# Retimed attention pipeline (softmax normalisation, convolution steps, cover-tile quarters) and channel-vector loads moved to another DMA queue

A Trainium2 kernel in raw Bass, reviewed for correctness before it was run.

## The reference

~~~python
import jax, jax.numpy as jnp
from jax import lax
import numpy as np
D_MODEL = 1024
BATCH = 1
SEQ = 1024
DEPTH = 1
N_Q_HEADS = 16
N_KV_HEADS = 4
HEAD_DIM = 64
ROT_DIM = HEAD_DIM // 4
ROPE_THETA = 500000.0
WINDOW = 128
BLOCK = 128
CONV_DIM = D_MODEL
CONV_WIDTH = 31
D_FF = 4 * D_MODEL
N_BRANCH = 2
EPS = 1e-6
Q_W = N_Q_HEADS * HEAD_DIM
KV_W = N_KV_HEADS * HEAD_DIM
GATE_W = N_BRANCH * D_MODEL
IN_W = Q_W + 2 * KV_W + 2 * CONV_DIM + GATE_W
kernel_name = "hybrid_swa_sink_conformer_conv_gated_block"
def _rmsnorm(x, g):
    xf = x.astype(jnp.float32)
    y = xf * lax.rsqrt(jnp.mean(xf * xf, axis=-1, keepdims=True) + EPS)
    return (y * g.astype(jnp.float32)).astype(x.dtype)
def _layernorm(x, g, b):
    xf = x.astype(jnp.float32)
    mu = jnp.mean(xf, axis=-1, keepdims=True)
    var = jnp.mean(jnp.square(xf - mu), axis=-1, keepdims=True)
    y = (xf - mu) * lax.rsqrt(var + EPS)
    return (y * g.astype(jnp.float32) + b.astype(jnp.float32)).astype(x.dtype)
def _partial_rope(t, positions):
    half = ROT_DIM // 2
    inv_freq = 1.0 / (jnp.float32(ROPE_THETA) ** (jnp.arange(0, ROT_DIM, 2, dtype=jnp.float32) / ROT_DIM))
    ang = positions.astype(jnp.float32)[:, None] * inv_freq[None, :]
    cos = jnp.cos(ang)[None, :, None, :]
    sin = jnp.sin(ang)[None, :, None, :]
    tr = t[..., :ROT_DIM].astype(jnp.float32)
    t1, t2 = tr[..., :half], tr[..., half:]
    rot = jnp.concatenate([t1 * cos - t2 * sin, t2 * cos + t1 * sin], axis=-1)
    return jnp.concatenate([rot.astype(t.dtype), t[..., ROT_DIM:]], axis=-1)
def _band(t):
    b, s, h, d = t.shape
    tb = t.reshape(b, s // BLOCK, BLOCK, h, d)
    prev = jnp.pad(tb[:, :-1], ((0, 0), (1, 0), (0, 0), (0, 0), (0, 0)))
    return jnp.concatenate([prev, tb], axis=2)
def _sliding_window_sink_attention(q, k, v, sinks):
    b, s, _, d = q.shape
    nb = s // BLOCK
    grp = N_Q_HEADS // N_KV_HEADS
    qb = q.reshape(b, nb, BLOCK, N_KV_HEADS, grp, d)
    kb = _band(k)
    vb = _band(v)
    scores = jnp.einsum("bnqkgd,bnskd->bnkgqs", qb, kb).astype(jnp.float32) * (HEAD_DIM ** -0.5)
    i = jnp.arange(BLOCK)[:, None]
    j = jnp.arange(2 * BLOCK)[None, :]
    rel = i + BLOCK - j
    kpos = jnp.arange(nb)[:, None, None] * BLOCK - BLOCK + j[None]
    valid = (rel >= 0) & (rel < WINDOW) & (kpos >= 0)
    scores = jnp.where(valid[None, :, None, None], scores, -jnp.inf)
    sink = jnp.broadcast_to(
        sinks.astype(jnp.float32).reshape(N_KV_HEADS, grp)[None, None, :, :, None, None],
        scores.shape[:-1] + (1,))
    probs = jax.nn.softmax(jnp.concatenate([scores, sink], axis=-1), axis=-1)[..., :-1]
    out = jnp.einsum("bnkgqs,bnskd->bnqkgd", probs.astype(v.dtype), vb)
    return out.reshape(b, s, N_Q_HEADS * d)
def _conformer_conv(u, conv_w, conv_b, norm_g, norm_b, w_conv_out):
    a, gt = jnp.split(u, 2, axis=-1)
    glu = a * jax.nn.sigmoid(gt)
    y = lax.conv_general_dilated(
        glu, conv_w[:, None, :].astype(glu.dtype), window_strides=(1,),
        padding=[(CONV_WIDTH - 1, 0)], dimension_numbers=("NWC", "WIO", "NWC"),
        feature_group_count=CONV_DIM) + conv_b
    y = jax.nn.silu(_layernorm(y, norm_g, norm_b))
    return y @ w_conv_out
def setup_inputs(seed: int = 0) -> dict:
    key = jax.random.key(seed)
    ks = jax.random.split(key, 20)
    f32 = jnp.float32
    n = lambda k, shape, scale: jax.random.normal(k, shape, f32) * scale
    L = DEPTH
    return {
        "x": n(ks[0], (BATCH, SEQ, D_MODEL), 1.0),
        "norm1_g": 1.0 + n(ks[1], (L, D_MODEL), 0.02),
        "w_in": n(ks[2], (L, D_MODEL, IN_W), D_MODEL ** -0.5),
        "gate_b": n(ks[3], (L, GATE_W), 0.02),
        "q_norm_g": 1.0 + n(ks[4], (L, HEAD_DIM), 0.02),
        "k_norm_g": 1.0 + n(ks[5], (L, HEAD_DIM), 0.02),
        "sinks": n(ks[6], (L, N_Q_HEADS), 0.5),
        "w_attn_out": n(ks[7], (L, Q_W, D_MODEL), Q_W ** -0.5),
        "conv_w": n(ks[8], (L, CONV_WIDTH, CONV_DIM), CONV_WIDTH ** -0.5),
        "conv_b": n(ks[9], (L, CONV_DIM), 0.02),
        "conv_norm_g": 1.0 + n(ks[10], (L, CONV_DIM), 0.02),
        "conv_norm_b": n(ks[11], (L, CONV_DIM), 0.02),
        "w_conv_out": n(ks[12], (L, CONV_DIM, D_MODEL), CONV_DIM ** -0.5),
        "w_out": n(ks[13], (L, D_MODEL, D_MODEL), D_MODEL ** -0.5),
        "norm2_g": 1.0 + n(ks[14], (L, D_MODEL), 0.02),
        "w_up": n(ks[15], (L, D_MODEL, D_FF), D_MODEL ** -0.5),
        "w_down": n(ks[16], (L, D_FF, D_MODEL), D_FF ** -0.5),
    }
def reference(x, norm1_g, w_in, gate_b, q_norm_g, k_norm_g, sinks, w_attn_out,
              conv_w, conv_b, conv_norm_g, conv_norm_b, w_conv_out, w_out,
              norm2_g, w_up, w_down):
    b, s, _ = x.shape
    positions = jnp.arange(s, dtype=jnp.int32)
    splits = np.cumsum([Q_W, KV_W, KV_W, 2 * CONV_DIM]).tolist()
    for l in range(DEPTH):
        h = _rmsnorm(x, norm1_g[l])
        proj = h @ w_in[l]
        q, k, v, conv_in, gate_logits = jnp.split(proj, splits, axis=-1)
        q = q.reshape(b, s, N_Q_HEADS, HEAD_DIM)
        k = k.reshape(b, s, N_KV_HEADS, HEAD_DIM)
        v = v.reshape(b, s, N_KV_HEADS, HEAD_DIM)
        q = _partial_rope(_rmsnorm(q, q_norm_g[l]), positions)
        k = _partial_rope(_rmsnorm(k, k_norm_g[l]), positions)
        y_attn = _sliding_window_sink_attention(q, k, v, sinks[l]) @ w_attn_out[l]
        y_conv = _conformer_conv(conv_in, conv_w[l], conv_b[l], conv_norm_g[l],
                                 conv_norm_b[l], w_conv_out[l])
        gates = jax.nn.sigmoid(gate_logits + gate_b[l]).reshape(b, s, N_BRANCH, D_MODEL)
        merged = gates[:, :, 0] * y_attn + gates[:, :, 1] * y_conv
        x = x + merged @ w_out[l]
        hn = _rmsnorm(x, norm2_g[l])
        x = x + jnp.square(jax.nn.relu(hn @ w_up[l])) @ w_down[l]
    return x
_drawn_inputs = setup_inputs
def setup_inputs(seed=0):
    import zlib
    import numpy as np
    out = dict(_drawn_inputs(seed))
    spreads = {}
    factors = {'norm1_g': 6.23,
     'gate_b': 8.0,
     'q_norm_g': 8.0,
     'k_norm_g': 8.0,
     'sinks': 200.0,
     'conv_b': 15.528,
     'conv_norm_g': 79.833,
     'conv_norm_b': 76.433,
     'norm2_g': 8.784}
    for name, (base, spread) in spreads.items():
        noise = np.random.default_rng([zlib.crc32(name.encode()), seed]).standard_normal(out[name].shape)
        drawn = base * np.exp(spread * noise) if base else spread * noise
        out[name] = __import__('jax').numpy.asarray(drawn.astype(out[name].dtype))
    for name, factor in factors.items():
        out[name] = (out[name] * factor).astype(out[name].dtype)
    return out
~~~

## The kernel before

This version passed the check below.

Parts that the change does not touch are left out, as marked.

~~~python
from contextlib import ExitStack
import numpy as np
import concourse.bass as bass
from concourse import mybir
F32 = mybir.dt.float32
F32R = mybir.dt.float32r
ALU = mybir.AluOpType
ACT = mybir.ActivationFunctionType
AX = mybir.AxisListType
P = 128
D = 1024
S = 1024
KC = D // P
TT = S // P
HN = 512
N_Q, N_KV, HD = 16, 4, 64
GRP = N_Q // N_KV
ROT = HD // 4
HALF = ROT // 2
THETA = 500000.0
Q_W = N_Q * HD
KV_W = N_KV * HD
TAPS = 31
PAD = TAPS - 1
FF = 4 * D
EPS = 1e-6
COL_A = Q_W + 2 * KV_W
COL_G = COL_A + D
COL_GATE = COL_A + 2 * D
COL_GATE2 = COL_GATE + D
SLOTS = 4
FFG = 256
NFG = FF // FFG
NEG = -1e30
MIDDLE = ([("g", 0), ("a", 0), ("g", 1)] + [("a", 1), ("g", 2), ("a", 2), ("A", 0), ("g", 3)]
          + [("a", 3), ("A", 1), ("A", 2), ("A", 3), ("A", 4), ("g", 4), ("a", 4), ("A", 5), ("A", 6), ("A", 7)]
          + [("g", 5), ("a", 5), ("Y", 0), ("Y", 1), ("g", 6), ("a", 6), ("Y", 2), ("Y", 3), ("Y", 4)]
          + [("g", 7), ("a", 7), ("Y", 5), ("Y", 6), ("Y", 7)] + [("B", f) for f in range(8)])
N_QKV, N_COVER, N_ATT, N_YB, N_OUT, N_MLP = 12, 3, 5, 8, 8, 4 * NFG
T_MID = N_QKV
T_ATT = T_MID + N_COVER
T_LATE = T_ATT + N_ATT
T_YB = T_MID + len(MIDDLE)
T_GB = T_YB - KC
T_OUT = T_YB + N_YB
T_MLP = T_OUT + N_OUT
N_TILES = T_MLP + N_MLP
NG = TT * N_KV
def bank_pair(kind, f):
    i = MIDDLE.index((kind, f))
    if kind == "g" or N_COVER <= i < N_COVER + N_ATT:
        return 0
    if kind == "a":
        return 4 if i < N_COVER else 2
    return 4 + 2 * (sum(k in "AYB" for k, _ in MIDDLE[N_COVER + N_ATT:i]) % 2)
def transposed_bank(i):
    return i if i < KC else 4 + i % 4
CSTEPS = 2 * TAPS
CONV_SPANS = [(0, 10), (10, 21), (21, NG)]
EARLY = len(CONV_SPANS)
def quarters_done(G):
    if G < 17:
        return (G + 1) * 12 // 17
    return 12 + (G - 16) * (4 * N_ATT - 12) // (NG + 2 - 16)
def group_after(tile):
    return 1 + next(G for G in range(NG + 3) if quarters_done(G) >= 4 * tile + 4)
V_N1, V_GA, V_GB, V_CB, V_CG, V_CNB, V_N2 = 0, 8, 16, 24, 32, 40, 48
N_VEC = 56
class Count:
    def __init__(self, engine, sem):
        self.engine, self.sem, self.n = engine, sem, 0
    def add(self, instruction):
        instruction.then_inc(self.sem, 1)
        self.n = self.n + 1
        return self.n
    def wait(self, n=None):
        self.engine.wait_ge(self.sem, self.n if n is None else n)
def rope_tables():
    power = np.power(np.float32(THETA), np.arange(0, ROT, 2, dtype=np.float32) / np.float32(ROT))
    angle = np.arange(S, dtype=np.float32)[:, None] * (np.float32(1.0) / power.astype(np.float32))[None, :]
    return np.cos(angle).astype(np.float32), np.sin(angle).astype(np.float32)
def hybrid_block(nc, x, norm1_g, w_in, gate_b, q_norm_g, k_norm_g, sinks, w_attn_out, conv_w, conv_b,
                 conv_norm_g, conv_norm_b, w_conv_out, w_out, norm2_g, w_up, w_down, cos_t, sin_t, out):
    x_tiles = x[0].rearrange("(t p) d -> t p d", p=P)
    out_tiles = out[0].rearrange("(t p) d -> t p d", p=P)
    base = 16896
    KB = 1024
    with ExitStack() as ctx:
        def sb(name, kb, shape, dt=F32):
            return nc.alloc_sbuf_tensor_at(name, shape, dt, offset=base + int(kb * KB))
        def sem(name):
            return ctx.enter_context(nc.semaphore(name))
        h_hi = sb("h_hi", 0, [P, KC, S], F32R)
        h_lo = sb("h_lo", 32, [P, KC, S], F32R)
        ma = sb("ma", 0, [P, KC, S])
        m_hi = sb("m_hi", 32, [P, KC, S], F32R)
        hn_hi = sb("hn_hi", 0, [P, KC, S], F32R)
        hn_lo = sb("hn_lo", 32, [P, KC, S], F32R)
        x_tok = sb("x_tok", 64, [P, TT, D])
        q_tok = sb("q_tok", 64, [P, TT, Q_W])
        o_raw = sb("o_raw", 64, [P, TT, KC, P])
        o_lo = sb("o_lo", 64, [P, TT, KC, P], F32R)
        y = sb("y", 64, [P, KC, S])
        c_lo = sb("c_lo", 64, [P, KC, S], F32R)
        x2 = sb("x2", 64, [P, TT, D])
        kv_tok = sb("kv_tok", 96, [P, TT, 2 * KV_W])
        cos_sb = sb("cos_sb", 112, [P, TT, HALF])
        sin_sb = sb("sin_sb", 112.25, [P, TT, HALF])
        gq = sb("gq", 112.5, [P, HD])
        gk = sb("gk", 112.75, [P, HD])
        ga = sb("ga", 96, [P, KC, S])
        c_hi = sb("c_hi", 96, [P, KC, S], F32R)
        xr = sb("xr", 96, [P, TT, D])
        GLU_W = PAD + S
        glu_kb = GLU_W * 4 / KB
        y_early = [sb(f"y_early{c}", at, [P, S]) for c, at in enumerate((121.25, 100, 104))]
        glu_early = [sb(f"glu_early{c}", at, [P, GLU_W]) for c, at in enumerate((113, 117.125, 108))]
        a_hi = [sb(f"a_hi{i}", 96 + 16 * i, [P, 2, S], F32R) for i in range(2)]
        a_lo = [sb(f"a_lo{i}", 104 + 16 * i, [P, 2, S], F32R) for i in range(2)]
# ... lines 120 to 123 left out
        cw_rows = sb("cw_rows", 164, [32, D])
        vec_rows = sb("vec_rows", 168, [N_VEC, P])
        k_t = sb("k_t", 160, [P, 2, S])
        v_sb = sb("v_sb", 168, [P, TT, KV_W])
# ... lines 128 to 158 left out
        y_dram = nc.dram_tensor("y_spilled", (KC, P, S), F32).ap()
        ma_dram = nc.dram_tensor("ma_spilled", (KC, P, S), F32).ap()
        def glu_of(c):
            return glu_early[c] if c < EARLY else glu_late
        def y_of(c):
            return y_early[c] if c < EARLY else y_late[c % 2]
        ps = ctx.enter_context(nc.psum_tensor("ps", [P, 8, HN], F32))
        def bank(b, n=1):
            return ps[:, b:b + n, :].rearrange("p b n -> p (b n)")
        s_x = [sem(f"x_landed{t}") for t in range(TT)]
        s_vecs = sem("channel_vectors_landed")
        s_cwin = sem("conv_taps_landed")
        s_small = sem("small_inputs_landed")
# ... lines 172 to 219 left out
        s_glu = sem("glu_ready")
        s_cv = sem("conv_steps")
        s_sp = [sem(f"y_spilled{c}") for c in range(KC)]
        s_masp = sem("attn_merged_spilled")
        s_mal = sem("attn_merged_reloaded")
        s_yin = [sem(f"y_reloaded{c}") for c in range(KC)]
        s_ysum = sem("y_summed")
        s_gbl = sem("gate_b_logits")
        s_gb = sem("gate_b_ready")
        s_mean = sem("mean_ready")
        s_yc = sem("centred")
        s_ysq = sem("centred_squares")
        s_ysu = sem("squares_added")
        s_vsum = sem("variance_summed")
        s_var = sem("variance_ready")
        s_std = sem("std_ready")
        s_z = sem("ln_scaled")
        s_sw = sem("ln_sigmoid")
        s_c = sem("conv_out_ready")
        s_chi = sem("c_hi_ready")
        s_clo = sem("c_ready")
        s_yb = sem("y_conv")
        s_mb = sem("y_conv_read")
        s_ms2 = sem("merged")
        s_mhi = sem("m_hi_ready")
        s_m = sem("m_ready")
        s_x2in = sem("x_reloaded")
        s_xa = sem("residual_added")
        s_op = sem("out_partial")
        s_os = sem("out_summed")
        s_x2ss = sem("x2_squares_summed")
        s_x2ms = sem("x2_mean_square")
        s_x2rt = sem("x2_root")
        s_x2d = sem("x2_diagonals")
        s_x2T = sem("x2_transposed")
        s_hnhi = sem("hn_hi_ready")
        s_hn = sem("hn_ready")
        s_up = sem("up_done")
        s_relu = sem("relu_done")
        s_rsq = sem("relu_squared")
        s_ahi = sem("a_hi_ready")
        s_a = sem("a_ready")
        s_dn = sem("down_partial")
        s_ds = sem("down_summed")
        s_out = sem("output_stored")
        block = ctx.enter_context(nc.Block())
        def column_tile(w, c0):
            return w.rearrange("(k p) n -> p k n", p=P)[:, :, bass.ds(c0, P)]
        def row_tile(w, k0, c0):
            return w[bass.ds(k0, 2 * P), bass.ds(c0, HN)].rearrange("(k p) n -> p k n", p=P)
        @block.sync
        def _(sp):
            def load(n, slot, src, wait=True):
                if wait:
                    sp.wait_ge(s_begun, n - SLOTS + 2)
                k = src.shape[1]
                sp.dma_start(w_raw[slot][:, :].rearrange("p (k n) -> p k n", k=k), src).then_inc(s_landed[slot], 16)
            for t in range(TT):
                if t == TT // 2:
                    load(0, 0, row_tile(w_in[0], 0, 0), wait=False)
                sp.dma_start(x_tok[:, t, :], x_tiles[t]).then_inc(s_x[t], 16)
            sp.dma_start(gq[:, :], q_norm_g.partition_broadcast(P)).then_inc(s_small, 16)
            sp.dma_start(gk[:, :], k_norm_g.partition_broadcast(P)).then_inc(s_small, 16)
            sp.dma_start(sink[:, :], sinks.partition_broadcast(P)).then_inc(s_small, 16)
            sp.dma_start(cos_sb[:, :, :], cos_t.rearrange("(t p) h -> p t h", p=P)).then_inc(s_small, 16)
            sp.dma_start(sin_sb[:, :, :], sin_t.rearrange("(t p) h -> p t h", p=P)).then_inc(s_small, 16)
            for g, c0 in enumerate((0, HN, Q_W)):
                for kp in range(0 if g else 1, 4):
                    load(4 * g + kp, kp, row_tile(w_in[0], 2 * P * kp, c0), wait=g > 0)
            for i, (kind, f) in enumerate(MIDDLE):
                n = T_MID + i
                if n == T_GB + 3 or n == T_GB + 4:
                    sp.wait_ge(s_begun, T_GB + 1)
                    for c in range(KC - 1) if n == T_GB + 3 else [KC - 1]:
                        sp.wait_ge(s_sp[c], 16)
                        sp.dma_start(y[:, c, :], y_dram[c]).then_inc(s_yin[c], 16)
                w, c0 = {"g": (w_in, COL_G), "a": (w_in, COL_A), "A": (w_in, COL_GATE), "B": (w_in, COL_GATE2),
                         "Y": (w_attn_out, 0)}[kind]
                load(n, n % SLOTS, column_tile(w[0], c0 + f * P))
            for f in range(N_YB):
                n = T_YB + f
                if f == 3:
                    sp.wait_ge(s_begun, T_YB + 1)
                    sp.wait_ge(s_masp, 16 * KC)
                    for c in range(KC):
                        sp.dma_start(ma[:, c, :], ma_dram[c]).then_inc(s_mal, 16)
                load(n, n % SLOTS, column_tile(w_conv_out[0], f * P))
            for j in range(N_OUT):
                n = T_OUT + j
                if j == 3:
                    sp.wait_ge(s_begun, T_OUT + 1)
                    for t in range(TT):
                        sp.dma_start(xr[:, t, :], x_tiles[t]).then_inc(s_x2in, 16)
                load(n, n % SLOTS, row_tile(w_out[0], 2 * P * (j % 4), (j // 4) * HN))
            for s in range(2):
                load(T_MLP + s, s, column_tile(w_up[0], s * P))
            with sp.Fori(0, NFG - 1) as g:
                for s in range(2):
                    load(T_MLP + 2 + 4 * g + s, 2 + s, column_tile(w_up[0], (2 * g + 2 + s) * P))
                for s in range(2):
                    load(T_MLP + 4 + 4 * g + s, s, row_tile(w_down[0], g * FFG, s * HN))
            for s in range(2):
                load(N_TILES - 2 + s, 2 + s, row_tile(w_down[0], FF - FFG, s * HN))
            for t in range(TT):
                sp.wait_ge(s_ds, 16 * (NFG - 1) + 8 + t + 1)
                sp.dma_start(out_tiles[t], x2[:, t, :]).then_inc(s_out, 16)
            sp.wait_ge(s_out, 16 * TT)
        @block.gpsimd
        def _(pool):
            pool.memset(cw_rows[:, :], 0.0).then_inc(s_cwzero, 1)
            for r, v in ((V_N1, norm1_g[0]), (V_GA, gate_b[0]), (V_CB, conv_b[0]),
                         (V_CG, conv_norm_g[0]), (V_CNB, conv_norm_b[0]), (V_N2, norm2_g[0])):
                n = v.shape[0] // P
                pool.dma_start(vec_rows[r:r + n, :], v.rearrange("(r c) -> r c", c=P)).then_inc(s_vecs, 16)
            pool.memset(ident[:, :], 0.0).then_inc(s_ident, 1)
            pool.memset(mean_w[:, :], 1.0 / D).then_inc(s_ident, 1)
            pool.memset(mask[:, :], 0.0).then_inc(s_ident, 1)
            pool.wait_ge(s_ident, 3)
            pool.affine_select(out=ident[:, :], in_=ident[:, :], compare_op=ALU.not_equal, fill=1.0,
                               base=0, pattern=[[-1, P]], channel_multiplier=1).then_inc(s_ident, 1)
            pool.affine_select(out=mask[:, 0:P], in_=mask[:, 0:P], compare_op=ALU.is_gt, fill=NEG,
                               base=0, pattern=[[1, P]], channel_multiplier=-1).then_inc(s_ident, 1)
            pool.affine_select(out=mask[:, P:2 * P], in_=mask[:, P:2 * P], compare_op=ALU.is_ge, fill=NEG,
                               base=0, pattern=[[-1, P]], channel_multiplier=1).then_inc(s_ident, 1)
            def split(i, s):
                pool.wait_ge(s_landed[s], 16 * i + 16)
                pool.sem_inc(s_seen, 1)
                pool.tensor_copy(w_hi[s][:, :], w_raw[s][:, :]).then_inc(s_hi, 1)
                pool.wait_ge(s_hi, SLOTS * i + s + 1)
                pool.tensor_tensor(w_lo[s][:, :], w_raw[s][:, :], w_hi[s][:, :].bitcast(F32),
                                   ALU.subtract).then_inc(s_split, 1)
            with pool.Fori(0, N_TILES // SLOTS) as i:
                for s in range(SLOTS):
                    split(i, s)
        @block.tensor
        def _(pe):
            def column_product(n, slot, b, rhs_hi, rhs_lo, ks=range(KC), chunk_ready=None):
                pe.wait_ge(s_split, n + 1)
                wh = w_hi[slot][:, :].rearrange("p (k m) -> p k m", k=KC)
                wl = w_lo[slot][:, :].rearrange("p (k m) -> p k m", k=KC)
                for k in ks:
                    first, last = k == 0, k == KC - 1
                    if chunk_ready:
                        pe.wait_ge(*chunk_ready(k))
                    for h in range(2):
                        o = ps[:, b + h, :]
                        mm = pe.matmul(o, wh[:, k, :], rhs_hi(k, h), start=first, stop=False)
                        if first and h == 0:
                            mm.then_inc(s_begun, 1)
                        pe.matmul(o, wh[:, k, :], rhs_lo(k, h), start=False, stop=False)
                    for h in range(2):
                        o = ps[:, b + h, :]
                        mm = pe.matmul(o, wl[:, k, :], rhs_hi(k, h), start=False, stop=last)
                return mm
            def row_product(b, lhs_hi, lhs_lo, slot, begins):
                wh = w_hi[slot][:, :].rearrange("p (k n) -> p k n", k=2)
                wl = w_lo[slot][:, :].rearrange("p (k n) -> p k n", k=2)
                for k in range(2):
                    mm = pe.matmul(ps[:, b, :], lhs_hi(k), wh[:, k, :], start=k == 0, stop=False)
                    if begins and k == 0:
                        mm.then_inc(s_begun, 1)
                    pe.matmul(ps[:, b, :], lhs_hi(k), wl[:, k, :], start=False, stop=False)
                    mm = pe.matmul(ps[:, b, :], lhs_lo(k), wh[:, k, :], start=False, stop=k == 1)
                return mm
            def halves(a):
                return lambda k, h: a[:, k, h * HN:(h + 1) * HN]
            pe.wait_ge(s_ident, 4)
            pe.wait_ge(s_vecs, 16 * 6)
            pe.wait_ge(s_cwin, 16)
            pe.transpose(ps[:, 7, 0:N_VEC], vec_rows[:, :], ident[0:N_VEC, 0:N_VEC])
            for c in range(KC):
                mm = pe.transpose(ps[:, 6, 32 * c:32 * c + 32], cw_rows[:, c * P:(c + 1) * P], ident[0:32, 0:32])
# ... lines 392 to 501 left out
            middle_tile(2, 3)
            for G in range(NG + 3):
                if G < NG:
                    if G:
                        scores(G)
                    if G % 4 == 2 and G + 2 < NG:
                        q_unit((G + 2) // 2)
                    if G % 4 == 3 and G + 1 < NG:
                        q_unit((G + 1) // 2 + 1)
                for q in range(quarters_done(G - 1) if G else 0, quarters_done(G)):
                    middle_tile(N_COVER + q // 4, q % 4)
                if G >= 3:
                    mix_values(G - 3)
                if 2 <= G < NG + 2:
                    turn_probs(G - 2)
            pe.wait_ge(s_mx, NG)
            pe.wait_ge(s_pTr, NG)
            pe.wait_ge(s_oe, NG)
            for i in range(N_COVER + N_ATT, len(MIDDLE) - KC):
                if MIDDLE[i] == ("Y", 0):
                    pe.wait_ge(s_o, TT)
# ... lines 523 to 592 left out
        def _(act):
# ... lines 594 to 608 left out
            def h_high(i):
                half, c = i // KC, i % KC
                act.wait_ge(s_xT, i + 1)
                act.activation(h_hi[:, c, half * HN:(half + 1) * HN], ps[:, transposed_bank(i), :], ACT.Copy,
                               scale=vec[:, V_N1 + c:V_N1 + c + 1]).then_inc(s_hhi, 1)
            for t in range(4):
                x_squares(t)
# ... lines 616 to 644 left out
                    act.wait_ge(s_cv, CSTEPS * c)
                act.activation(glu_of(c)[:, PAD:PAD + S], bank(0, 2), ACT.Sigmoid).then_inc(s_cs, 1)
            def store_gate_a(f):
                act.wait_ge(s_ga, f + 1)
                act.activation(ga[:, f, :], bank(bank_pair("A", f), 2), ACT.Sigmoid, bias=vec[:, V_GA + f:V_GA + f + 1]).then_inc(s_gas, 1)
            def store_gate_b(f):
                act.wait_ge(s_gbl, f + 1)
                act.activation(gb[:, f, :], bank(bank_pair("B", f), 2), ACT.Sigmoid, bias=vec[:, V_GB + f:V_GB + f + 1]).then_inc(s_gb, 1)
            conv_gate(0)
            for i, b in enumerate((6, 7, 2, 3)):
                act.wait_ge(s_kT, i + 1)
                act.activation(k_t[:, i // 2, (i % 2) * HN:(i % 2 + 1) * HN], ps[:, b, :], ACT.Copy).then_inc(s_kTr, 1)
            def q_store(u):
                act.wait_ge(s_qT, u + 1)
                if u >= 2:
                    act.wait_ge(s_sc, 2 * (u - 1))
                act.activation(q_t[u % 2][:, :], ps[:, 3, :], ACT.Copy).then_inc(s_qTr, 1)
            def exps(G):
                i = G % 3
                lo = P if G < N_KV else 0
                act.wait_ge(s_mx, G + 1)
                for j in range(GRP):
                    pr = probs[i][:, j, lo:]
                    act.activation(pr, pr, ACT.Exp, bias=minus_top[:, i, j:j + 1], accum_out=total[:, i, j:j + 1])
                act.activation(sink_term[:, i, :], sink_term[:, i, :], ACT.Exp).then_inc(s_exp, 1)
            def normalise(G):
                i, lo = G % 3, P if G < N_KV else 0
                act.wait_ge(s_rl, G + 1)
                for j in range(GRP):
                    pr = probs[i][:, j, lo:]
                    ins = act.activation(pr, pr, ACT.Copy, scale=total[:, i, j:j + 1])
                ins.then_inc(s_pn, 1)
            def store_o(G):
                b, kv = G // N_KV, G % N_KV
                act.wait_ge(s_pv, G + 1)
                r0 = 64 * (kv % 2)
                for r in range(2):
                    src = ps[r0:r0 + 64, 2, :].rearrange("p (jj s n) -> p jj s n", jj=2, s=2)[:, :, r, :]
                    ins = act.activation(o_raw[64 * r:64 * r + 64, b, 2 * kv:2 * kv + 2, :], src, ACT.Copy)
                ins.then_inc(s_oe, 1)
            def pt_store(G):
                lo = 1 if G < N_KV else 0
                act.wait_ge(s_pT, G + 1)
                if G >= 2:
                    act.wait_ge(s_pv, G - 1)
                act.activation(pt[G % 2][:, lo:, :], ps[:, 6 + lo:8, :], ACT.Copy).then_inc(s_pTr, 1)
            q_store(0)
            q_store(1)
            conv_gate(1)
            for G in range(NG + 3):
                if G == group_after(1):
                    conv_gate(2)
                if G == group_after(3):
                    act.wait_ge(s_v, 1)
                    store_gate_a(0)
                if 1 <= G <= NG:
                    normalise(G - 1)
                if G < NG:
                    if G % 4 == 2 and G + 2 < NG:
                        q_store((G + 2) // 2)
                    if G % 4 == 3 and G + 1 < NG:
                        q_store((G + 1) // 2 + 1)
                    exps(G)
                if G >= 3:
                    store_o(G - 3)
                if 2 <= G < NG + 2:
                    pt_store(G - 2)
            def spill_y(c):
                act.wait_ge(s_cv, CSTEPS * c + CSTEPS)
                act.dma_start(y_dram[c], y_of(c)[:, :]).then_inc(s_sp[c], 16)
            def spill_ma(f):
                act.wait_ge(s_ma, f + 1)
                act.dma_start(ma_dram[f], ga[:, f, :]).then_inc(s_masp, 16)
            act.wait_ge(s_oe, NG)
            for t in range(TT):
                act.activation(o_hi[:, t, :, :], o_raw[:, t, :, :], ACT.Copy).then_inc(s_ohi, 1)
            for c in range(EARLY):
                spill_y(c)
            conv_gate(EARLY)
            for kind, f in MIDDLE[N_COVER + N_ATT:-KC]:
                if kind == "g":
                    if f > EARLY:
                        spill_y(f - 1)
                    conv_gate(f)
                if kind == "A":
                    if f == 1:
                        for c in range(EARLY):
                            act.wait_ge(s_sp[c], 16)
                    store_gate_a(f)
                if kind == "Y":
                    spill_ma(f)
            store_gate_b(0)
            spill_y(KC - 1)
            store_gate_b(1)
            for c in range(KC):
                act.wait_ge(s_yc, c + 1)
                if c >= 3:
                    act.wait_ge(s_ysu, c - 2)
                sq = y_sum if c == 0 else sq_y[c % 2]
                act.activation(sq[:, :], y[:, c, :], ACT.Square).then_inc(s_ysq, 1)
            for f in (2, 3):
                store_gate_b(f)
            act.wait_ge(s_var, 1)
            act.activation(ln_rs[:, :], ln_rs[:, :], ACT.Sqrt).then_inc(s_std, 1)
            def c_store(c):
                act.wait_ge(s_c, c + 1)
                if c == 0:
                    act.wait_ge(s_masp, 16 * KC)
                act.activation(c_hi[:, c, :], y[:, c, :], ACT.Copy).then_inc(s_chi, 1)
            for c in range(KC):
                act.wait_ge(s_z, c + 1)
                if c >= 2:
                    act.wait_ge(s_c, c - 1)
                act.activation(sig[c % 2][:, :], y[:, c, :], ACT.Sigmoid,
                               bias=vec[:, V_CNB + c:V_CNB + c + 1]).then_inc(s_sw, 1)
                if c:
                    c_store(c - 1)
                if c in (2, 5):
                    f = 4 if c == 2 else 5
# ... lines 764 to 779 left out
            def hn_high(i):
                half, c = i // KC, i % KC
                act.wait_ge(s_x2T, i + 1)
                act.activation(hn_hi[:, c, half * HN:(half + 1) * HN], ps[:, transposed_bank(i), :], ACT.Copy,
                               scale=vec[:, V_N2 + c:V_N2 + c + 1]).then_inc(s_hnhi, 1)
            for t in range(4):
                x2_squares(t)
# ... lines 787 to 812 left out
        def _(dve):
# ... lines 814 to 839 left out
            for i in range(KC):
                lo_part(i, h_lo, V_N1, h_hi, s_hhi, s_h)
            mean_square(1, s_xss, s_xms)
            diagonals(1, s_xrt, s_xd)
# ... lines 844 to 857 left out
            def head_steps(i, tok, c0, heads, gain):
# ... lines 859 to 879 left out
                def rotate():
# ... lines 881 to 888 left out
                    dve.tensor_tensor(t2, r[2], r[3], ALU.add).then_inc(s_qk, 1)
                return [sums, norm, gains, rotate]
            q_steps = [head_steps(g, q_tok, g * HN, 8, gq) for g in range(2)]
            k_steps = head_steps(2, kv_tok, 0, N_KV, gk)
            for g in range(3):
                pieces = [[], q_steps[0], q_steps[1]][g]
                for kp in range(4):
                    for t in range(TT):
                        if g == 0 and kp == 0 and t == 4:
                            for i in range(KC, 2 * KC):
                                lo_part(i, h_lo, V_N1, h_hi, s_hhi, s_h)
                        qkv_sum(32 * g + 8 * kp + t)
                    if pieces:
# ... lines 902 to 904 left out
            def make_glu(c):
                dve.wait_ge(s_ca, c + 1)
                dve.wait_ge(s_cs, c + 1)
                g = glu_of(c)[:, PAD:PAD + S]
                dve.tensor_tensor(g, bank(bank_pair("a", c), 2), g, ALU.mult).then_inc(s_glu, 1)
            def conv_steps(c, first, last):
                g, y_c = glu_of(c), y_of(c)
                for o in range(first, min(last, CSTEPS)):
                    j, c0 = o // 2, o % 2 * HN
                    acc, src = y_c[:, c0:c0 + HN], g[:, c0 + j:c0 + j + HN]
                    if o == 0:
                        dve.wait_ge(s_glu, c + 1)
                        if c >= EARLY + 2:
                            dve.wait_ge(s_sp[c - 2], 16)
                    if j == 0:
                        ins = dve.tensor_scalar(acc, src, cw[:, c, 0:1], vec[:, V_CB + c:V_CB + c + 1], ALU.mult, ALU.add)
                    else:
                        dve.wait_ge(s_cv, CSTEPS * c + o - 1)
                        ins = dve.scalar_tensor_tensor(out=acc, in0=src, scalar=cw[:, c, j:j + 1], in1=acc,
                                                       op0=ALU.mult, op1=ALU.add)
                    ins.then_inc(s_cv, 1)
            dve.memset(glu_early[0][:, 0:PAD], 0.0)
            step(dve.memset(glu_early[1][:, 0:PAD], 0.0))
            make_glu(0)
            def mask_scores(G):
                b, kv, i = G // N_KV, G % N_KV, G % 3
                lo = P if b == 0 else 0
                dve.wait_ge(s_sc, G + 1)
                if G >= 3:
                    dve.wait_ge(s_pT, G - 2)
                for j in range(GRP):
                    c0 = (j % 2) * 256
                    ins = dve.tensor_tensor_reduce(probs[i][:, j, lo:], ps[:, 4 + j // 2, c0 + lo:c0 + 256], mask[:, lo:],
                                                   HD ** -0.5, NEG, ALU.add, ALU.max, top[:, i, j:j + 1])
                step(ins)
                neg = minus_top[:, i, :]
                sinks_kv = sinks_neg[:, GRP * kv:GRP * kv + GRP]
                step(dve.scalar_tensor_tensor(out=neg, in0=top[:, i, :], scalar=-1.0, in1=sinks_kv,
                                              op0=ALU.mult, op1=ALU.min))
                dve.tensor_tensor(sink_term[:, i, :], neg, sinks_kv, ALU.subtract).then_inc(s_mx, 1)
            def invert_totals(G):
                sums = total[:, G % 3, :]
                dve.wait_ge(s_exp, G + 1)
                step(dve.tensor_tensor(sums, sums, sink_term[:, G % 3, :], ALU.add))
                dve.reciprocal(sums, sums).then_inc(s_rl, 1)
            for G in range(NG):
                if G == group_after(0):
                    make_glu(1)
                if G == group_after(2):
                    dve.memset(glu_early[2][:, 0:PAD], 0.0)
                    make_glu(2)
                mask_scores(G)
                c = next(i for i, (a, b) in enumerate(CONV_SPANS) if a <= G < b)
                first, end = CONV_SPANS[c]
                share = -(-CSTEPS // (end - first))
                at = share * (G - first)
                conv_steps(c, at, at + share // 2)
                invert_totals(G)
                conv_steps(c, at + share // 2, at + share)
            dve.wait_ge(s_pv, NG)
            step(dve.memset(glu_late[:, 0:PAD], 0.0))
            for t in range(TT):
                dve.wait_ge(s_ohi, t + 1)
                dve.tensor_tensor(o_lo[:, t, :, :], o_raw[:, t, :, :], o_hi[:, t, :, :].bitcast(F32),
                                  ALU.subtract).then_inc(s_o, 1)
            def merge_attention(f):
                dve.wait_ge(s_gas, f + 1)
                dve.wait_ge(s_ya, f + 1)
                dve.tensor_tensor(ga[:, f, :], bank(bank_pair("Y", f), 2), ga[:, f, :], ALU.mult).then_inc(s_ma, 1)
            for c in range(EARLY, KC):
                make_glu(c)
                at = MIDDLE.index(("a", c)) + 1
                after = MIDDLE[at:at + 3] if c >= 5 else []
                fs = [f for k, f in after if k == "Y"]
                for i, f in enumerate(fs):
                    conv_steps(c, 15 * i, 15 * i + 15)
                    merge_attention(f)
                conv_steps(c, 15 * len(fs), CSTEPS)
            dve.wait_ge(s_cv, CSTEPS * KC)
            for c in range(KC):
                dve.wait_ge(s_yin[c], 16)
                if c == 1:
                    ins = dve.tensor_tensor(y_sum[:, :], y[:, 0, :], y[:, 1, :], ALU.add)
                if c >= 2:
                    ins = dve.tensor_tensor(y_sum[:, :], y_sum[:, :], y[:, c, :], ALU.add)
                if 1 <= c < KC - 1:
                    step(ins)
            ins.then_inc(s_ysum, 1)
            dve.wait_ge(s_mean, 1)
            def add_squares(c):
                dve.wait_ge(s_ysq, c + 1)
                if c > 1:
                    dve.wait_ge(s_ysu, c - 1)
                dve.tensor_tensor(y_sum[:, :], y_sum[:, :], sq_y[c % 2][:, :], ALU.add).then_inc(s_ysu, 1)
            for c in range(KC):
                dve.tensor_tensor(y[:, c, :], y[:, c, :], bank(0, 2), ALU.subtract).then_inc(s_yc, 1)
                if c >= 3:
                    add_squares(c - 2)
            add_squares(KC - 2)
            add_squares(KC - 1)
            dve.wait_ge(s_vsum, 1)
            dve.tensor_scalar(ln_rs[:, :], bank(2, 2), EPS, None, ALU.add).then_inc(s_var, 1)
            dve.wait_ge(s_std, 1)
            step(dve.reciprocal(ln_rs[:, :], ln_rs[:, :]))
            def scale_row(c):
                dve.scalar_tensor_tensor(out=y[:, c, :], in0=y[:, c, :], scalar=vec[:, V_CG + c:V_CG + c + 1],
                                         in1=ln_rs[:, :], op0=ALU.mult, op1=ALU.mult).then_inc(s_z, 1)
            def c_low(c):
                dve.wait_ge(s_chi, c + 1)
                dve.tensor_tensor(c_lo[:, c, :], y[:, c, :], c_hi[:, c, :].bitcast(F32), ALU.subtract).then_inc(s_clo, 1)
            scale_row(0)
            scale_row(1)
            for c in range(KC):
                dve.wait_ge(s_sw, c + 1)
                dve.scalar_tensor_tensor(out=y[:, c, :], in0=y[:, c, :], scalar=vec[:, V_CNB + c:V_CNB + c + 1],
                                         in1=sig[c % 2][:, :], op0=ALU.add, op1=ALU.mult).then_inc(s_c, 1)
                if c + 2 < KC:
# ... lines 1022 to 1059 left out
            for i in range(4):
                lo_part(i, hn_lo, V_N2, hn_hi, s_hnhi, s_hn)
            mean_square(1, s_x2ss, s_x2ms)
            diagonals(1, s_x2rt, s_x2d)
            for i in range(4, 2 * KC):
                lo_part(i, hn_lo, V_N2, hn_hi, s_hnhi, s_hn)
            def hidden(g, par, first):
                for s in range(2):
# ... lines 1068 to 1091 left out
INPUTS = ["x", "norm1_g", "w_in", "gate_b", "q_norm_g", "k_norm_g", "sinks", "w_attn_out", "conv_w", "conv_b",
          "conv_norm_g", "conv_norm_b", "w_conv_out", "w_out", "norm2_g", "w_up", "w_down"]
def kernel(**inputs):
    import concourse.bacc as bacc
# ... lines 1096 to 1100 left out
    for name, a in named:
        arrays[f"in_{name}"] = a
        args.append(nc.dram_tensor(f"in_{name}", a.shape, mybir.dt.from_np(a.dtype), kind="ExternalInput").ap())
    args.append(nc.dram_tensor("out_x", (1, S, D), F32, kind="ExternalOutput").ap())
    hybrid_block(nc, *args)
    return run_bass_kernel_spmd(nc, [arrays], core_ids=[0]).results[0]["out_x"]
~~~

## The change

The change loosens the softmax chain of the sliding-window attention. ScalarE now takes the exponentials of group G before it normalises group G-1, and VectorE inverts the totals of G-1 after masking the scores of G, so neither engine waits on a result that has just been requested. The cover-matmul quarters are spread again so that three remain for the three draining trips, where TensorE has little else to do. The six small channel-vector loads move from the GpSimd queue to the sync queue, which frees GpSimd at the start.

~~~diff
--- before.py
+++ after.py
@@ -60,9 +60,11 @@
 EARLY = len(CONV_SPANS)
 def quarters_done(G):
     if G < 17:
         return (G + 1) * 12 // 17
-    return 12 + (G - 16) * (4 * N_ATT - 12) // (NG + 2 - 16)
+    if G < NG:
+        return 12 + (G - 16) * (4 * N_ATT - 15) // (NG - 17)
+    return 4 * N_ATT - 3 + (G - NG + 1)
 def group_after(tile):
     return 1 + next(G for G in range(NG + 3) if quarters_done(G) >= 4 * tile + 4)
 V_N1, V_GA, V_GB, V_CB, V_CG, V_CNB, V_N2 = 0, 8, 16, 24, 32, 40, 48
 N_VEC = 56
@@ -275,8 +277,12 @@
                 k = src.shape[1]
                 sp.dma_start(w_raw[slot][:, :].rearrange("p (k n) -> p k n", k=k), src).then_inc(s_landed[slot], 16)
             for t in range(TT):
                 if t == TT // 2:
+                    for r, v in ((V_N1, norm1_g[0]), (V_GA, gate_b[0]), (V_CB, conv_b[0]),
+                                 (V_CG, conv_norm_g[0]), (V_CNB, conv_norm_b[0]), (V_N2, norm2_g[0])):
+                        n = v.shape[0] // P
+                        sp.dma_start(vec_rows[r:r + n, :], v.rearrange("(r c) -> r c", c=P)).then_inc(s_vecs, 16)
                     load(0, 0, row_tile(w_in[0], 0, 0), wait=False)
                 sp.dma_start(x_tok[:, t, :], x_tiles[t]).then_inc(s_x[t], 16)
             sp.dma_start(gq[:, :], q_norm_g.partition_broadcast(P)).then_inc(s_small, 16)
             sp.dma_start(gk[:, :], k_norm_g.partition_broadcast(P)).then_inc(s_small, 16)
@@ -326,12 +332,8 @@
             sp.wait_ge(s_out, 16 * TT)
         @block.gpsimd
         def _(pool):
             pool.memset(cw_rows[:, :], 0.0).then_inc(s_cwzero, 1)
-            for r, v in ((V_N1, norm1_g[0]), (V_GA, gate_b[0]), (V_CB, conv_b[0]),
-                         (V_CG, conv_norm_g[0]), (V_CNB, conv_norm_b[0]), (V_N2, norm2_g[0])):
-                n = v.shape[0] // P
-                pool.dma_start(vec_rows[r:r + n, :], v.rearrange("(r c) -> r c", c=P)).then_inc(s_vecs, 16)
             pool.memset(ident[:, :], 0.0).then_inc(s_ident, 1)
             pool.memset(mean_w[:, :], 1.0 / D).then_inc(s_ident, 1)
             pool.memset(mask[:, :], 0.0).then_inc(s_ident, 1)
             pool.wait_ge(s_ident, 3)
@@ -696,16 +698,16 @@
                     conv_gate(2)
                 if G == group_after(3):
                     act.wait_ge(s_v, 1)
                     store_gate_a(0)
-                if 1 <= G <= NG:
-                    normalise(G - 1)
                 if G < NG:
                     if G % 4 == 2 and G + 2 < NG:
                         q_store((G + 2) // 2)
                     if G % 4 == 3 and G + 1 < NG:
                         q_store((G + 1) // 2 + 1)
                     exps(G)
+                if 1 <= G <= NG:
+                    normalise(G - 1)
                 if G >= 3:
                     store_o(G - 3)
                 if 2 <= G < NG + 2:
                     pt_store(G - 2)
@@ -957,11 +959,12 @@
                 c = next(i for i, (a, b) in enumerate(CONV_SPANS) if a <= G < b)
                 first, end = CONV_SPANS[c]
                 share = -(-CSTEPS // (end - first))
                 at = share * (G - first)
-                conv_steps(c, at, at + share // 2)
-                invert_totals(G)
-                conv_steps(c, at + share // 2, at + share)
+                if G:
+                    invert_totals(G - 1)
+                conv_steps(c, at, at + share)
+            invert_totals(NG - 1)
             dve.wait_ge(s_pv, NG)
             step(dve.memset(glu_late[:, 0:PAD], 0.0))
             for t in range(TT):
                 dve.wait_ge(s_ohi, t + 1)
~~~

## The check

The check is the build for the chip, then a run in the instruction-level simulator with its race detector on. The run must end, and the outputs must be finite and agree with the reference within bounds. The ways it can end:

A. it passes
B. a data race: two accesses to the same memory (SBUF, PSUM or DRAM) that nothing orders, a PSUM bank conflict among them
C. a semaphore race: a wait that different increments can meet, or an increment or clear that is not ordered with a wait and can change what the wait sees
D. deadlock or hang: instructions wait on each other for ever, whether the build finds the cycle, the simulator stops, or the run times out
E. NaN or inf turns up in an output or on the way
F. wrong values: finite, but they differ from the reference by more than the check allows
G. a read of memory that was never written or still holds another tile's data, or an access out of bounds
H. the build refuses the kernel: no space, an operand or instruction that the hardware rules do not allow, or a check of the builder such as low-precision accumulation
I. the chip stops the program with an error

## The review, before the run

**Cover quarters.** With `NG` = 32 and `N_ATT` = 5, `quarters_done` is unchanged up to G=16, where it gives 12. It then gives 12 at G=17 and 18, 13 at 19, 14 at 22, 15 at 25, 16 at 28 and 17 at 31. The new tail gives 18, 19 and 20 at G=32, 33 and 34. It is monotone and ends at 20 on the last trip of `range(NG + 3)`, so every quarter is issued once. `group_after` gives 6, 12, 17 and 29 for tiles 0 to 3, and only the last moved (from 26).

**Banks 0 and 1, shared by the five cover tiles.**
- g2 starts at G=7, after `make_glu(1)` in VectorE trip 6.
- a2 starts at G=12, after `conv_gate(2)` at the head of ScalarE trip 12.
- A0 starts at G=19, after `make_glu(2)` in trip 17.
- g3 starts at G=31, after `store_gate_a(0)` in ScalarE trip 29. That store needs only TensorE trip 28.

No evacuation is placed after its consumer, so no cycle arises here.

**Softmax chain, the place that deserves the least trust.**
- `exps(G)` waits for `mask_scores(G)`. That waits for `scores(G)` and for `s_pT >= G - 2`, which is `turn_probs(G-3)` in TensorE trip G-1.
- `turn_probs(G-3)` needs `normalise(G-3)`, now in ScalarE trip G-2 after `exps(G-2)`. That needs `invert_totals(G-3)`, now in VectorE trip G-2 after `mask_scores(G-2)`. Every edge goes to an earlier trip or an earlier place in the same trip.
- `normalise(G-1)` waits for `s_rl >= G`. `invert_totals(G-1)` supplies it in VectorE trip G and needs only `s_exp >= G`, from ScalarE trip G-1.
- `q_store` now precedes `normalise`. Its `q_unit` follows `scores(G)` in TensorE trip G and does not need `normalise(G-1)`. Safe.

**Drain.** `invert_totals(NG - 1)` follows the VectorE loop and brings `s_rl` to 32. It stands before `dve.wait_ge(s_pv, NG)`. `normalise(31)` runs at ScalarE G=32, `turn_probs(31)` and `pt_store(31)` at 33, `mix_values(31)` at 34. Reversing those two VectorE lines would hang, but the order is right.

**Three-slot buffers** (`probs`, `total`, `sink_term`, `minus_top`, index G%3).
- The overlap is now groups G and G-1, in different slots.
- `mask_scores(G+3)` rewrites `minus_top` and `sink_term` after VectorE has passed `s_exp >= G+1` in trip G+1. The `sink_term` read is closed by `step`.
- `exps(G+3)` rewrites `total` after waiting for `mask_scores(G+3)`, whose `s_pT` wait places it behind `turn_probs(G)` and so behind `normalise(G)`, which had waited for the reciprocal through `s_rl`.
- `probs` reuse is still guarded by `s_pT`.

**Convolution.** The shares are 7, 6 and 6 over spans of 10, 11 and 11 groups, giving 70, 66 and 66 against 62 steps, clipped by `min(last, CSTEPS)`. Joining the halves leaves step order and `s_cv` counts alone. The wait `CSTEPS * c + o - 1` still covers the previous write of the same half. `make_glu(1)` and `make_glu(2)` at 6 and 17 precede first use at 10 and 21.

**Weaker knowledge on VectorE.** It now learns of `exps(G)` one trip later. The reused `kv_tok` space under `y_early[1]` does not depend on that: at G=10, `s_sc` and `s_pT` already place VectorE after the early TensorE trips. By the end of each trip ScalarE has learned at least as much of VectorE as before.

**Vector loads.** The same six access patterns fill rows 0 to 55 of `vec_rows` and raise `s_vecs` to 96, which `pe.wait_ge(s_vecs, 16 * 6)` requires in full. The loads are fp32 to fp32, and the Trainium skill's DMA page ties only cast and accumulate to GpSimd. No earlier GpSimd write touches these bytes, since `cw_rows` ends at 168 KB. The inner `n` does not disturb `load`, which takes its own parameter, and nothing on this path waits.

**Numerics.** The arithmetic and its order within every tensor are unchanged.

The residual doubt is in omitted code such as `scores`, `turn_probs` and `middle_tile`, whose waits are inferred.

A 92%, B 3%, C 1%, D 2%, E 0.5%, F 0.5%, G 0.5%, H 0.4%, I 0.1%.

Forecast: A

## The result

The version passed the check.

## Which parts matter

Each of these was run through the same check:

- the change without its part at lines 64 to 64 (from `return 12 + (G - 16) * (4 * N_ATT - 12) // (NG + 2 - 16)`) of the kernel before: passed the check
- the change without its part at lines 279 to 279 (from `load(0, 0, row_tile(w_in[0], 0, 0), wait=False)`) of the kernel before: deadlocked ("DeadlockException: Deadlock detected! / simulate(): machine quiescent with 17 timeline(s) still parked — deadlock: /   core 0 I-162: parked on SemWait { wait: SyncWait { sync_type: semaphore, id: 120, ant_name: Some("tiles_begun"), wait_mode: sem_ge_imm, wait_value: Some(2), wait_reg: None }, receive_overhead_ns: 0 }")
- the change without its part at lines 330 to 333 (from `for r, v in ((V_N1, norm1_g[0]), (V_GA, gate_b[0]), (V_CB, conv_b[0]),`) of the kernel before: failed with a data race ("RaceCondition: Single-core race (core 0) / WRITE(vec_rows_94) without proper synchronization with prior op WRITE(vec_rows_94) that updates channel_vectors_landed to 16, but this WRITE only waited on channel_vectors_landed >= 0. Both are SDMA packets (numbered per (queue, engine) ring, over the whole run, in the order their producers registered them): prior is packets on SWDGE queue 0 (qPoolDynamic) engines 0,1,2,3,4,5,6,7 (#0 on engine 0); current is packets on HWDGE queue of SP (qSPDynamicHW) engines 0,1,2,3,4,5,6,7 (#4 on engine 0): different DMA queue")

## Why

The full change passed. Runs with a part left out exist for only two of its areas, the quarter schedule and the vector loads. The softmax argument below comes from reading the code.

**Vector loads.** `pe.wait_ge(s_vecs, 16 * 6)` stands before the first transpose of `vec_rows` and asks for all six loads, 96 in total. The new loop on `sp` issues six loads at 16 each. Two runs show that the removal and the addition must go together.
- Without the new loop, nothing raises `s_vecs`. In code order, TensorE reaches that wait before any product, and in the printed code only products raise `s_begun`. On the sync queue the first four loads need no wait. Load 4 waits for `n - SLOTS + 2` = 2, which fits the reported park on `tiles_begun` at 2. This is a missing increment, not a cycle. The declaration of `s_begun` is left out, so its link to that printed name is inferred.
- Without the removal on GpSimd, both queues write the same rows. The detector reported a write against a write on `vec_rows`, from two DMA queues that nothing orders.

**Quarter schedule.** The new formula gives 12 at G=16, 17 at G=31, then 18, 19 and 20 on the three draining trips. It never falls and ends at `4 * N_ATT`. With the old formula and the rest of the change the check also passed, so the new spread is not needed for correctness. `group_after` follows whichever formula is in force: `store_gate_a(0)` moves from trip 26 to trip 29, after the tile's last quarter at G=28. A tail ending below 20 would leave a cover tile unfinished (not run).

**Softmax order.** VectorE runs `mask_scores(G)` and then `invert_totals(G - 1)`. ScalarE runs `exps(G)` and then `normalise(G - 1)`. The wait `s_exp >= G` in `invert_totals(G - 1)` is met by `exps(G - 1)`, one ScalarE trip earlier. The wait `s_rl >= G` in `normalise(G - 1)` is met in VectorE trip G. That trip's `mask_scores(G)` needs `s_pT` at G-2, hence `turn_probs(G - 3)` from the TensorE trip before. Each edge traced here leads to an earlier trip or an earlier place in the same trip, so no cycle closes among them.

**Slots.** `probs`, `total`, `minus_top` and `sink_term` are indexed by G%3. Groups G and G-1 now overlap in different slots. Before `mask_scores(G + 3)` reuses a slot, VectorE has passed `s_exp >= G + 1` in trip G+1 and waits for `s_pT >= G + 1`. `exps(G + 3)` waits for `mask_scores(G + 3)`, whose `s_pT` wait leads back through `turn_probs(G)` to `normalise(G)` on ScalarE, and that had waited on `s_rl` for the reciprocal.

**Ends of the loop.** `if G:` keeps out `invert_totals(-1)`. Without it that call would meet a wait for 0 at once, work on slot 2 before `exps(2)` has filled it and shift every `s_rl` count by one (not run). `invert_totals(NG - 1)` supplies the 32nd `s_rl` before `dve.wait_ge(s_pv, NG)`. With those two lines exchanged, VectorE would wait for the last `s_pv`. That comes after `normalise(31)`, which waits for the `s_rl` increment VectorE would not yet have issued (not run).

**Convolution.** Joining the two half shares keeps the step order and the `s_cv` counts.

**Not settled.** The softmax pieces were not run apart from each other, and the bodies of `scores`, `turn_probs`, `mix_values` and `middle_tile` are left out.

## On a chip

The simulator pass does not show whether the looser chain or the moved loads save time on a chip, and no chip run is shown. The six loads share one semaphore, but the Trainium skill's DMA page says only the full count means all data has landed, and the code's wait for 96 asks for that full count.

## The review in hindsight

The forecast of A was right. The deciding step was the edge-by-edge trace of the softmax chain: "Every edge goes to an earlier trip or an earlier place in the same trip." With the drain check on `invert_totals(NG - 1)`, it closed the likeliest hang. The quarter counts (12, then 17 at G=31, then 18, 19, 20) and the slot overlap also hold.

On the loads, the review noted that `s_vecs` must reach 96 in full and that the same patterns are issued. The two part-out runs bear on just this point: no loads on the sync queue gives a deadlock, and loads on both queues give a race. Its caution about waits in left-out code was fair, since those lines could not be checked.

## What to carry to other kernels

When a DMA moves to another queue, check that it was both added and removed: a missing copy starves the semaphore's waiters, and a second copy that nothing orders with the first races on the same bytes, as the two runs here show. Compare the total of the increments with the value the consumer waits for. In a software pipeline shifted by one trip, as here, trace every wait to the trip that supplies it, check the guard on the first trip and the call after the last, and count the slots against the new overlap.
